# A change to a kernel

A Trainium2 kernel in Tile. Each change is traced through the code before it is run; then its result is given, and at the end why.

## The inputs

From the reference program:

~~~python
D_MODEL = 1024
BATCH = 1
SEQ = 256
DEPTH = 2
N_MIXERS = 2
N_POOL_LAYERS = (DEPTH + 1) // 2
N_MOBA_LAYERS = DEPTH // 2
POOL_WINDOWS = (2, 4, 8, 16)
N_POOL_GROUPS = len(POOL_WINDOWS)
POOL_GROUP = D_MODEL // N_POOL_GROUPS
HEAD_DIM = 64
N_HEADS = D_MODEL // HEAD_DIM
MOBA_BLOCK = 256
MOBA_TOPK = 3
Q_CHUNK = 128
NUM_BUCKETS = 32
MAX_DISTANCE = 1024
D_FF = 4 * D_MODEL
EPS = 1e-6
DEPTH_2 = 1
N_META = 16
GDN_HEADS = D_MODEL // 256
GDN_DK = 128
GDN_DV = 128
FOX_HEADS = D_MODEL // 128
FOX_DH = 64
D_MIX = GDN_HEADS * GDN_DV + FOX_HEADS * FOX_DH
CONV_K = 4
CHUNK = 64
BLOCK_Q = 128
D_FF_2 = -(-8 * D_MODEL // (3 * 256)) * 256
MASK_VALUE = -1e30
GDN_QKV = 2 * GDN_HEADS * GDN_DK + GDN_HEADS * GDN_DV
IN_SIZES = (GDN_HEADS * GDN_DK, GDN_HEADS * GDN_DK, GDN_HEADS * GDN_DV, GDN_HEADS * GDN_DV,
            GDN_HEADS, GDN_HEADS,
            FOX_HEADS * FOX_DH, FOX_HEADS * FOX_DH, FOX_HEADS * FOX_DH, FOX_HEADS)
D_IN = sum(IN_SIZES)
def setup_inputs(seed=0):
    out = dict(first_inputs(seed))
    for name, value in second_inputs(seed + 1).items():
        if name != "x":
            out[name + "_2"] = value
    return out
def setup_inputs(seed=0):
    import zlib
    import numpy as np
    out = dict(_drawn_inputs(seed))
    spreads = {}
    factors = {'norm_mix': 6.763,
     'norm_mlp': 3.533,
     'pool_scale': 3.283,
     'attn_norm_w_2': 3.532,
     'gdn_norm_w_2': 22.208,
     'ffn_norm_w_2': 12.621,
     'final_norm_w_2': 23.117,
     'fgate_b_2': 2.99}
    for name, (base, spread) in spreads.items():
        noise = np.random.default_rng([zlib.crc32(name.encode()), seed]).standard_normal(out[name].shape)
        drawn = base * np.exp(spread * noise) if base else spread * noise
        out[name] = __import__('jax').numpy.asarray(drawn.astype(out[name].dtype))
    for name, factor in factors.items():
        out[name] = (out[name] * factor).astype(out[name].dtype)
    return out
~~~

## The kernel

This version passes the check below. Parts that the changes do not touch are left out, as marked.

~~~python
import numpy as np
import concourse.bacc as bacc
import concourse.bass as bass
import concourse.tile as tile
from concourse import mybir
from concourse.bass_utils import run_bass_kernel_spmd
F32 = mybir.dt.float32
F32R = mybir.dt.float32r
I32 = mybir.dt.int32
AF = mybir.ActivationFunctionType
ALU = mybir.AluOpType
P = 128
D = 1024
KT = D // P
S = 256
NMETA = 16
T2 = NMETA + S
# ... lines 18 to 23 left out
GH = 4
# ... lines 25 to 29 left out
B_FIRST = 4 * 128
# ... lines 31 to 40 left out
C_FEAT = 0.6
T2K = 8
R_LEFT = 10
# ... lines 44 to 51 stand in the diff
F_INV = 6
R_INV = 1.6
S_AT, T_AT, V_AT = 1, 2, 3
# ... lines 55 to 63 left out
def shape_constants():
# ... lines 65 to 78 left out
    for g, w in enumerate(POOL_WINDOWS):
# ... lines 80 to 83 left out
        first = near / cnt[None, :] - own
        bd[:, B_FIRST + g * P:B_FIRST + (g + 1) * P] = first
        pooled1[0, g * S:g * S + P] = first.sum(0)
# ... lines 87 to 94 left out
    return np.eye(P, dtype=np.float32), bd, mk, onehot, pooled1
V_NMIX0, V_NMLP0, V_NMIX1, V_NMLP1, V_ATT, V_FFN, V_C = 0, 1, 2, 3, 4, 5, 6
V_B = 7
V_BG, V_POOL = 15, 16
def interleave(main, filler, ratio=None):
    owed = 0.0
    for r in main:
        owed += r if ratio is None else ratio
        while owed >= 1.0:
            owed -= 1.0
            next(filler, None)
    for _ in filler:
        pass
def filled(main, filler):
    owed = 0.0
    for r in main:
        owed += r
        while owed > 0:
            owed -= next(filler, owed)
    for _ in filler:
        pass
def costing(gen, cost):
    for _ in gen:
        yield cost
FIRST_STEPS = """
s101:mraw s001:mraw bn win2:acc s100:raw s000:raw wp:raw wph1 g2:split s00m0:acc ident s110:split s00m1
s10m0:acc g3 wpl1 win0:acc s11m0:mm s10m1 s00r win1:mm s010:split wph0 s00t s011:raw gate3 s111:mraw s10r g0:raw
gate2 s00c s01m0:tp phf1 phf2 wpl0 s10t phf0 s210:split s10c pst0 win3:tp pst1 phi1 plo1 phi0 s01m1 s11m1 pst2
s01r plo0 s211:mraw phf3 s11r pst3 phi3 g1 wu10 s01t s01c s300:split plo3 phi2 phf4 s11t s11c phf5 plo2 gate0
pst4 phf6 phf7 pst6 prod0:acc pst5 phi6 phi4 phi5 prod1:acc pst7 plo6 phi7 s21m0:acc plo4 s21m1 s21r po0 plo5
s301:split s21t tok0:mm:tp po3 po2 prod2:mm gate1 plo7 s21c po1 wuh10 tok1 prod3:acc sh0:raw tok2 tok3 po4 sh1
wul10 po5 tok4:tp:acc po6 tok5 add00 po7 s310:mraw add10 sq00 tok6 wu00 tok7 s30m0:acc add01 s30m1 add11 sq11
sq10 sq01 y1 col0 y2 s30r xn0v s30t s311:split wuh11 xn1v feat0:acc xn0a s30c feat1 feat2:mm feat3 col1 xn1a
mhf0 mhi0 s31m0:mm mhf1 mhi1 wuh00 sh2:mraw sh3 mlo0 up10 feat4:tp mlo1 wul11 up11 wul00 wuh01 s31m1 up00 feat5
wul01 col2 sh4:split s31r col3 mhf2 mhi2 s31t mlo2 s31c up01 mhf3 mhi3 up12 wu11 col4 mhf4 mlo3 mhi4 mlo4
feat6:tp sh5 up02 wu01 wuh12 wuh13 sh6:split col5 mhf5 wul12 feat7 mhi5 wul13 wuh02 mlo5 sh7 wul02 wuh03 up13
col6 up03 up14 mhf6 up15 col7 mhi6 mlo6 wul03 up04 mhf7 up05 wu21 up16 up06 mhi7 mlo7 up07 up17 wu20
"""
def build(tc, a, out):
    nc = tc.nc
    vec, act, pe, pool, sp = nc.vector, nc.scalar, nc.tensor, nc.gpsimd, nc.sync
    from contextlib import ExitStack
    ctx = ExitStack()
    with ctx:
        const = ctx.enter_context(tc.tile_pool(name="const", bufs=1))
# ... lines 140 to 142 left out
        work = ctx.enter_context(tc.tile_pool(name="work", bufs=2))
# ... lines 144 to 147 left out
        def acc_tile(name):
            return pacc.tile([P, 512], F32, tag="acc", name=name)
        def mm_tile(name):
            return pmm.tile([P, 512], F32, tag="mm", name=name)
# ... lines 152 to 163 left out
        def set_fences():
            fences[:] = [last_on(e) for e in (mybir.EngineType.DVE, mybir.EngineType.Activation)]
        def later():
            st = ExitStack()
            for f in fences:
                st.enter_context(tc.issue_after(f))
            return st
        class Chunk:
            def __init__(self, src, name, raw=None, spare=0, inmraw=0):
# ... lines 173 to 175 left out
                if raw is not None:
                    sp.dma_start(raw[2], src)
                    self.raw[0] = raw[2]
            def piece(self, i):
                if i not in self.pieces:
                    self.piece_hi(i)
                    self.piece_lo(i)
                return self.pieces[i]
            def load(self, c0):
                if c0 not in self.raw:
                    n = min(2048, self.src.shape[1] - c0)
                    self.raw[c0] = raw_piece(self.src[:, c0:c0 + n], f"{self.name}_r{c0}")
            def piece_hi(self, i):
                c0 = i // 2 * 2048
                self.load(c0)
                r = self.raw[c0][:, i % 2 * PIECE:(i % 2 + 1) * PIECE]
                if i < self.spare or i < self.inmraw:
                    if i < self.inmraw:
                        both = p1.tile([P, 2048], F32R, tag="mraw", name=f"{self.name}_m{i}", bufs=2)
                    else:
                        both = big_tile(f"{self.name}_p{i}", F32R)
                    hi, lo = both[:, :PIECE], both[:, PIECE:2 * PIECE]
                else:
                    hi = wsp.tile([P, PIECE], F32R, tag="whi", name=f"{self.name}_h{i}")
                    lo = wsp.tile([P, PIECE], F32R, tag="wlo", name=f"{self.name}_l{i}")
                self.pieces[i] = (hi, lo)
                with later():
                    act.activation(hi, r, AF.Copy)
            def piece_lo(self, i):
                hi, lo = self.pieces[i]
                r = self.raw[i // 2 * 2048][:, i % 2 * PIECE:(i % 2 + 1) * PIECE]
                with later():
                    vec.tensor_tensor(lo, r, hi.bitcast(F32), ALU.subtract)
# ... lines 209 to 212 left out
        def split_chunk(src, name, spare=0):
            return Chunk(src, name, spare=spare)
        def mm3(ps, l, r, first, last):
            pe.matmul(ps, l[0], r[0], start=first, stop=False)
# ... lines 217 to 228 left out
        def vcol(v):
            return vecs[:, v * KT:(v + 1) * KT]
        class InOrder:
            def __init__(self, pe):
                self.pe, self.last = pe, None
            def go(self, f, a, k):
                with ExitStack() as st:
                    if self.last is not None:
# ... lines 237 to 245 left out
        def rsqrt_guess(v, n, name, rows=P, scale=1.0):
            y = work.tile([P, n], F32, tag=f"rs_y{n}", name=f"{name}_y", bufs=4)[:rows]
            h = work.tile([P, n], F32, tag=f"rs_h{n}", name=f"{name}_h", bufs=2)[:rows]
            t = work.tile([P, n], F32, tag=f"rs_t{n}", name=f"{name}_t", bufs=2)[:rows]
            pool.tensor_tensor(y, v, halves_of[:rows, :n], ALU.pow)
            vec.tensor_scalar(h, v, -0.5 * scale, None, ALU.mult)
            return y, h, t
        def rsqrt_step(y, h, t, n, scale=1.0):
            if n == 1:
                vec.scalar_tensor_tensor(t, y, y, h, ALU.mult, ALU.mult)
            else:
                vec.tensor_tensor(t, y, y, ALU.mult)
# ... lines 258 to 266 stand in the diff
            t = work.tile([P, n], F32, tag=f"rs_t{n}", name=f"{name}_t", bufs=2)[:rows]
            vec.tensor_scalar(y.bitcast(I32), v.bitcast(I32), -0.5, RSQRT_MAGIC, ALU.mult, ALU.add)
            vec.tensor_scalar(h, v, -0.5, None, ALU.mult)
            for _ in range(3):
                y = rsqrt_step(y, h, t, n)
            return y
        def square_sum(src, ss, n, name, rows=P):
            sq = work.tile([P, 512], F32, tag="sq", name=f"{name}_sq{n}", bufs=1)
# ... lines 275 to 284 stand in the diff
            for n in range(2):
                c = slice(n * 512, (n + 1) * 512)
                vec.tensor_scalar(xn[:, c], xs[:, c], y, None, ALU.mult)
            return xn
        def sums_of(xs, name, rows=P):
            ss = ss_tile(name)
            for n in range(2):
                square_sum(xs[:, n * 512:(n + 1) * 512], ss, n, name, rows)
            return ss
        def transposed_h(xn, scale, shift, hi, lo, c0, name, rows=P):
            for g in range(2):
                tp = tp_tile(f"{name}_tp{g}")
                for k in range(4):
                    kt = 4 * g + k
                    pe.transpose(tp[:, k * P:k * P + rows], xn[:, kt * P:(kt + 1) * P], ident[:rows, :rows])
                modulated_group(tp, scale, shift, hi, lo, c0, g, name, rows)
        def pair_scaled(tp, scale, shift, kt, name, rows=P, eng=act):
            hf = work.tile([P, T2 + 4], F32, tag="prob", name=f"{name}_hf{kt}", bufs=4)[:, :T2]
            hf = hf[:, :2 * P].rearrange("p (k n) -> p k n", k=2)[:, :, :rows]
            for k in range(2):
                o, src = hf[:, k], tp[:, (kt + k) % 4 * P:(kt + k) % 4 * P + rows]
                col = slice(kt + k, kt + k + 1)
                if eng is vec:
                    vec.tensor_scalar(o, src, scale[:, col], shift[:, col], ALU.mult, ALU.add)
                elif shift is None:
                    act.activation(o, src, AF.Copy, scale=scale[:, col])
                else:
                    act.activation(o, src, AF.Identity, bias=shift[:, col], scale=scale[:, col])
            return hf
        def pair_split(hf, hi, lo, c0, kt, rows=P):
            ks = slice(kt, kt + 2)
            h_ap = hi[:, ks, c0:c0 + rows]
            vec.tensor_copy(h_ap, hf)
            vec.tensor_tensor(lo[:, ks, c0:c0 + rows], hf, h_ap.bitcast(F32), ALU.subtract)
        def modulated_group(tp, scale, shift, hi, lo, c0, g, name, rows=P):
            for kt in (4 * g, 4 * g + 2):
                pair_split(pair_scaled(tp, scale, shift, kt, name, rows), hi, lo, c0, kt, rows)
        def hl_tiles(name, n):
            hi = big_tile(f"{name}_hi", F32R)[:, :KT * n].rearrange("p (k n) -> p k n", k=KT)
            lo = big_tile(f"{name}_lo", F32R)[:, :KT * n].rearrange("p (k n) -> p k n", k=KT)
            return hi, lo
        p1ctx = ExitStack()
        ctx.callback(p1ctx.close)
        p1 = p1ctx.enter_context(tc.tile_pool(name="p1", bufs=1))
# ... lines 329 to 334 left out
        act.activation(cact, vcol(V_C), AF.Silu)
        act.activation(c32[:, :, 0], vcol(V_C), AF.Silu)
        modcol = [const.tile([P, 4 * KT], F32, name=f"modcol{i}") for i in range(2)]
        gates = {}
        COL_OF = {0: 0, 1: 1, 3: 2, 4: 3}
        def gate_tile(i, j):
            if (i, j) not in gates:
                gates[i, j] = p1.tile([P, D], F32, tag="gate", name=f"gate{i}{j}", bufs=2)
            return gates[i, j]
# ... lines 344 to 349 left out
        def column(i, s, kt, w):
            dst = column_of(i, s, kt)
            vec.tensor_tensor_reduce(out=w, in0=w, in1=crow, scale=1.0, scalar=bias_of(i, s, kt), op0=ALU.mult,
# ... lines 353 to 365 left out
        def gate_units(i, j):
            units = []
            for hf in range(2):
                st = {}
                def unit(q, hf=hf, st=st):
# ... lines 371 to 373 left out
                    if q == 0:
                        st["ac"] = t2k(f"macc{i}{j}{hf}")
                    ac = st["ac"]
                    for k in range(4):
                        kt = 4 * q + k
                        w = r[:, k * 512:(k + 1) * 512]
                        if kt == 0:
                            vec.tensor_scalar(ac, w, cact[:, kt:kt + 1], None, ALU.mult)
                        else:
                            vec.scalar_tensor_tensor(ac, w, cact[:, kt:kt + 1], ac, ALU.mult, ALU.add)
                    if q == 0:
                        return
                    def sums(ac=ac):
                        tp = tp_tile(f"mps{i}{j}{hf}")
                        pe.matmul(tp, ones, ac, start=True, stop=True)
# ... lines 389 to 391 left out
                    if delay[0]:
                        sums_due.append(sums)
# ... lines 394 to 399 left out
        def add_to_x(ps, tok, n, gate, ss, name):
            xs = x[:, tok, n * 512:(n + 1) * 512]
            if callable(gate):
                gate = gate()
            if gate is None:
                vec.tensor_tensor(xs, ps, xs, ALU.add)
            else:
                tmp = t2k(f"{name}_t")
                vec.tensor_tensor(tmp, ps, gate[:, n * 512:(n + 1) * 512], ALU.mult)
                vec.tensor_tensor(xs, tmp, xs, ALU.add)
# ... lines 410 to 417 stand in the diff
                if final is not None:
                    src = [big_tile(f"{name}_q{t}")[:, :D] for t in range(2)]
                xn = [big_tile(f"{name}_xn{t}")[:, :D] for t in range(2)]
                tps = [None, None]
                ys = {}
                def add(t, n):
                    c = slice(n * 512, (n + 1) * 512)
                    add_to_x(ac[t, n], t, n, gate, None, f"{name}{t}{n}")
                    if final is not None:
                        vec.tensor_tensor(src[t][:, c], x[:, t, c], final[:, c], ALU.mult)
                def squares(t, n):
                    c = slice(n * 512, (n + 1) * 512)
# ... lines 430 to 436 stand in the diff
                        r = work.tile([P, 1], F32, tag="ssv", name=f"{name}r{t}", bufs=4)
                        vec.tensor_scalar(v[:, 0:1], ss[t][:, 0:1], ss[t][:, 1:2], D * EPS, ALU.add, ALU.add)
# ... lines 439 to 449 stand in the diff
                    for kt in range(KT):
                        pe.transpose(tps[t][kt // 4][:, kt % 4 * P:(kt % 4 + 1) * P], xn[t][:, kt * P:(kt + 1) * P], ident)
                def scaled(t, kt):
                    return pair_scaled(tps[t][kt // 4], scale, shift, kt, f"{name}{t}")
                def split(hf, t, kt):
                    pair_split(hf, *h, c0 + t * P, kt)
# ... lines 456 to 527 stand in the diff
        inorder.__enter__()
        bands = big_tile("bands")[:, :B_N]
        sp.dma_start(bands, a["bands"])
        halves = [slice(hf * 512, (hf + 1) * 512) for hf in range(2)]
        def first_tile(where, name):
            if where == "split":
# ... lines 534 to 537 left out
        def pair_sums(ss, name):
            v = work.tile([P, 2], F32, tag="ssv2", name=f"{name}_v", bufs=2)
            for t in range(2):
                vec.tensor_scalar(v[:, t:t + 1], ss[t][:, 0:1], ss[t][:, 1:2], D * EPS, ALU.add, ALU.add)
            return v
        crp = [acc_tile(f"crow{hf}") for hf in range(2)]
        ones1p = [acc_tile(f"ones1p{hf}") for hf in range(2)]
        for ps, c0 in ((crp, 0), (ones1p, D)):
            for hf in range(2):
                pe.matmul(ps[hf], ones[:1], rows0[:1, c0 + hf * 512:c0 + (hf + 1) * 512], start=True, stop=True)
        ss = [sums_of(x[:, t], f"n0{t}") for t in range(2)]
        y0 = rsqrt_col(pair_sums(ss, "n0"), 2, "n0", scale=32.0)
        for hf, c in enumerate(halves):
            act.activation(crow[:, c], crp[hf], AF.Silu)
        ones1 = [t2k(f"ones1{hf}") for hf in range(2)]
        for hf in range(2):
            act.activation(ones1[hf], ones1p[hf], AF.Copy)
        steps = {}
        loaded = {}
        banks = {"acc": acc_tile, "mm": mm_tile, "tp": tp_tile}
# ... lines 558 to 560 left out
        HALVES = ((0, 0), (0, 1), (1, 0), (1, 1), (2, 1), (3, 0), (3, 1))
        sums32 = {}
        secr = {}
        def section_load(sec, hf, q, where):
            src = a["w_mods"][HALVES.index((sec, hf)), q]
            r = loaded[sec, hf, q] = first_tile(where, f"wms{sec}{hf}{q}")
            for k in range(2):
                sp.dma_start(r[k], src[:, k * 1024:(k + 1) * 1024])
        def section_product(sec, hf, q, where=None):
# ... lines 570 to 572 left out
            for k in range(4):
                rows = slice(32 * k, 32 * k + 32)
                pe.matmul(ps[rows], c32[:, 4 * q + k], r[k // 2][:, k % 2 * 512:(k % 2 + 1) * 512], start=q == 0,
                          stop=q == 1)
        def section_rows(sec, hf):
            t = secr[sec, hf] = t2k(f"secr{sec}{hf}")
            act.activation(t, sums32[sec, hf], AF.Copy)
# ... lines 580 to 583 left out
        def section_columns(sec, hf):
# ... lines 585 to 587 left out
            if s == 2:
                vec.tensor_tensor(gate[:, h4], col, vcol(V_BG)[:, h4], ALU.add)
                vec.tensor_tensor(gate[:, h4], gate[:, h4], vcol(V_POOL)[:, h4], ALU.mult)
# ... lines 591 to 598 left out
        def column_load(which, kt, where=None):
# ... lines 600 to 602 left out
        def pooling(o, l, g):
            band = bands[:, B_BAND + g * P:B_BAND + (g + 1) * P]
            first = bands[:, B_FIRST + g * P:B_FIRST + (g + 1) * P]
            prev = bands[:, B_PREV + g * PADW:B_PREV + (g + 1) * PADW]
            pe.matmul(o[:, :P], l[0], first, start=True, stop=True)
# ... lines 608 to 619 left out
        hfs = {}
# ... lines 621 to 643 left out
        gate = const.tile([P, KT], F32, name="gate0")
        g1 = {}
        xadd = {}
        ss = [ss_tile(f"pool{t}") for t in range(2)]
# ... lines 648 to 652 left out
        def pool_gated(kt):
            hfs[kt] = work.tile([P, T2 + 4], F32, tag="prob", name=f"pool_o{kt}", bufs=4)[:, :S]
# ... lines 655 to 670 left out
        ys = []
# ... lines 672 to 679 left out
        def normalize(t, eng):
            if t not in xn:
                xn[t] = big_tile(f"mlp0_xn{t}")[:, :D]
            if eng is vec:
                vec.tensor_scalar(xn[t][:, :512], x[:, t, :512], ys[0][:, t:t + 1], None, ALU.mult)
            else:
                act.activation(xn[t][:, 512:], x[:, t, 512:], AF.Copy, scale=ys[0][:, t:t + 1])
        def by_feature(kt, where=None):
# ... lines 688 to 691 left out
        mlp0_h = hl_tiles("mlp0", S)
        wus = [Chunk(a["w_up00"][c], f"wu0{c}", spare=(0, 4)[c]) for c in range(NUP)]
        ups = {}
        def mlp_scaled(kt):
            hfs[kt] = work.tile([P, T2 + 4], F32, tag="prob", name=f"mlp0_hf{kt}", bufs=4)[:, :S]
            act.activation(hfs[kt], xnT[kt // 2][:, kt % 2], AF.Identity,
                           bias=modcol[0][:, 2 * KT + kt:2 * KT + kt + 1], scale=modcol[0][:, 3 * KT + kt:3 * KT + kt + 1])
        def up_first_chunk(c, kt):
            for t in range(2):
                if kt == 0:
                    ups[c, t] = acc_tile(f"up0{c}{t}")
                hl = [p[:, kt, t * P:(t + 1) * P] for p in mlp0_h]
# ... lines 704 to 707 left out
        for sec, hf in HALVES:
# ... lines 709 to 718 left out
        for i in range(2):
            step(f"wph{i}", wp.piece_hi, i)
            step(f"wpl{i}", wp.piece_lo, i)
        for kt in range(KT):
# ... lines 723 to 726 left out
            if kt < 4:
                step(f"g{kt}", column_load, 0, kt)
                step(f"gate{kt}", gate_sum, kt)
# ... lines 730 to 735 left out
            step(f"mhi{kt}", to_hi, mlp0_h, kt)
            step(f"mlo{kt}", to_lo, mlp0_h, kt)
        for t in range(2):
# ... lines 739 to 741 left out
            step(f"xn{t}v", normalize, t, vec)
            step(f"xn{t}a", normalize, t, act)
        step("y1", norm_factors, True)
        step("y2", norm_factors, False)
        for c in range(NUP):
            for i in range(4):
                if i % 2 == 0:
                    step(f"wu{c}{i // 2}", wus[c].load, i * PIECE)
                step(f"wuh{c}{i}", wus[c].piece_hi, i)
                step(f"wul{c}{i}", wus[c].piece_lo, i)
            for kt in range(KT):
                step(f"up{c}{kt}", up_first_chunk, c, kt)
        wu02 = split_chunk(a["w_up_0"][0], "wu02")
        last_load = [None]
        def last_chunk(c0):
            wu02.load(c0)
# ... lines 758 to 760 left out
        for word in FIRST_STEPS.split():
            name, *where = word.split(":")
# ... lines 763 to 767 left out
        set_fences()
        pending = gate_units(0, 1) + pair_units(1, 0) + gate_units(1, 0) + pair_units(1, 1) + gate_units(1, 1)
        ride_after = []
        def ride(left):
            if len(pending) > left:
                with later(), tc.issue_after(ride_after[0]) if ride_after else ExitStack():
# ... lines 774 to 776 left out
        def ws_steps(w, h, ft, ps, c0=0, n=S, grain=4):
            for kt in range(KT):
                mm3(ps, w(ft * PIECE + kt * P, P), hl(h, kt, slice(c0, c0 + n)), kt == 0, kt == KT - 1)
                if (kt + 1) % grain == 0:
                    yield
# ... lines 782 to 791 stand in the diff
                pass
        def split_to(dst_hi, dst_lo, src):
            act.activation(dst_hi, src, AF.Copy)
            vec.tensor_tensor(dst_lo, src, dst_hi.bitcast(F32), ALU.subtract)
        def rows_steps(nchunk, chunk, aT, name, before_last, tiles=None, hold=False):
            tiles = tiles or (acc_tile, acc_tile)
            ac = {(t, n): tiles[t](f"{name}{t}{n}") for t in range(2) for n in range(2)}
            def one(j, w, k, t, n, kk):
                c = k * D + n * 512
                mm3(ac[t, n], aT(j, k, t), w(c, 512), j == 0 and k == 0, j == nchunk - 1 and k == kk - 1)
            for j in range(nchunk):
# ... lines 803 to 809 left out
                else:
                    for k in range(kk):
                        w.piece(k)
                    if before_last:
                        before_last()
                    def last(t):
# ... lines 816 to 822 stand in the diff
                        return ac, last(1)
                    yield from last(1)
            return ac
        def drain(gen):
            while True:
                try:
                    next(gen)
                except StopIteration as e:
                    return e.value
        def prefetch(w, n=4):
            def go():
                for i in range(n):
                    w.piece(i)
            return go
        def mlp(i, h, w0, wn, at, ahead=None):
            def act2(src, name):
                n = src.shape[1]
                r = t2k(f"{name}r")[:, :n]
                act.activation(r, src, AF.Relu)
# ... lines 842 to 854 left out
            def up_first():
                ab = a_tile(0)
                for t in range(2):
                    ps = mm_tile(f"up{i}0{t}")
                    token_major(w0, h, t * P, P, ps)
# ... lines 860 to 866 left out
            def up(j):
                w = ahead if i == 0 and j == NUP else split_chunk(a[f"w_up_{i}"][j - (1, NUP)[i == 0]], f"wu{i}{j}")
                ab = a_tile(j)
                for pr in range(2):
                    ps = mm_tile(f"up{i}{j}{pr}")
# ... lines 872 to 886 left out
            def chunk(j):
                at(j)
                nxt = max(j + 1, len(acts)) if j != 1 or i else 0
                if nxt < 8 and nxt not in acts:
                    acts[nxt] = up(nxt)
# ... lines 892 to 898 stand in the diff
            m = work.tile([P, 1], F32, tag="pmax", name=f"{name}_m", bufs=4)
            nm = work.tile([P, 1], F32, tag="pnmax", name=f"{name}_nm", bufs=4)
            sm = work.tile([P, 1], F32, tag="psum", name=f"{name}_s", bufs=4)
            rs = work.tile([P, 1], F32, tag="prs", name=f"{name}_rs", bufs=4)
            vec.tensor_tensor_reduce(out=p, in0=ps, in1=bias, scale=1.0, scalar=-3e38, op0=ALU.add, op1=ALU.max,
# ... lines 904 to 910 left out
        def rel_bias_vector():
            rb = t2k("rb")[:32, :NH]
            oh = t2k("oh")[:32, :384]
            sp.dma_start(rb, a["rel_bias"])
            sp.dma_start(oh, a["onehot"])
            ps = tp_tile("rbps")
            pe.matmul(ps[:NH, :384], rb, oh, start=True, stop=True)
            wv = t2k("wv")[:NH, :384]
            vec.tensor_copy(wv[:, :256], ps[:NH, :256])
            vec.memset(wv[:, 256:], NEG)
            sp.dma_start(toep, wv)
        def attention(i, h, w0, wn):
# ... lines 923 to 926 left out
            ohl = hl_tiles("att_o", S)
            toep_ap = toep[:, :]
            st = {}
            def values(w, t):
                ps = mm_tile(f"v0{t}")
                token_major(w, h, t * P, P, ps)
                act.activation(vt[:, t, :512], ps, AF.Copy)
            def quarter_values(w, q):
                ps = mm_tile(f"v1{q}")
# ... lines 936 to 942 left out
                act.activation(vt[:, :, c0:c0 + 256], ps.rearrange("p (t d) -> p t d", t=2), AF.Copy)
                riding()
            def project(w, half, which, pr):
                dst, sc = ((qT, 0.125), (kT, 1.0))[which]
                ps = mm_tile(f"qk{which}{half}{pr}")
                for q in range(2):
                    yield from costing(ws_steps(w, h, 2 * pr + q, ps[:, q * S:(q + 1) * S], grain=2), 0.64)
# ... lines 950 to 952 left out
                ride_after[:] = [last_on(mybir.EngineType.DVE)]
                act.activation(o4, p4[:, :, ::-1] if which == 0 else p4, AF.Copy, scale=sc)
# ... lines 955 to 959 left out
            def scores(pr):
                heads = (2 * pr, 2 * pr + 1)
                Ts, pss = [], []
                for hd in heads:
# ... lines 964 to 966 left out
                    Ts.append(T)
                    pss.append(tp_tile(f"s{hd}"))
                for t, o in ((0, 0), (1, P)):
                    n = P * (t + 1)
                    for e, ps in enumerate(pss):
                        rows = slice(64 * e, 64 * e + 64)
                        pe.matmul(ps[:, o:o + n], qT[rows, pr, t * P:(t + 1) * P], kT[rows, pr, :n],
                                  start=True, stop=True)
                for hd, T, ps in zip(heads, Ts, pss):
                    both = t2k(f"sm{hd}")
                    st[hd] = []
                    for t, o in ((0, 0), (1, P)):
                        n = P * (t + 1)
                        st[hd].append(softmax_rows(ps[:, o:o + n], T[:, 256 - n:], n, f"sm{hd}{t}", both[:, o:o + n]))
            def transposes(hd):
                pp = st[hd]
                tp = acc_tile(f"pt{hd}")
# ... lines 984 to 988 left out
                act.activation(pt, tp[:, :384], AF.Copy)
                st[hd] = pt
            def pv(pr):
                po = acc_tile(f"pv{pr}")
                pts = [st.pop(2 * pr + e) for e in range(2)]
                for b, c in ((0, slice(0, 2 * P)), (1, slice(P, 2 * P))):
                    for e in range(2):
                        hd = 2 * pr + e
                        src = pts[e][:, 0:2 * P] if b == 0 else pts[e][:, 2 * P:3 * P]
                        pe.matmul(po[64 * e:64 * e + 64, c], vt[:, b, hd * 64:(hd + 1) * 64], src, start=b == 0, stop=b == 1)
# ... lines 999 to 1003 left out
            def wo(j, t):
                if t == 0:
                    wos.append(split_chunk(a["w_o"][j], f"wo{j}", spare=3 * j))
                ts = slice(t * P, (t + 1) * P)
                if j == 0:
# ... lines 1009 to 1015 stand in the diff
                        yield 1.28
            events = []
            for pr in range(NH // 2):
# ... lines 1019 to 1024 left out
            def beside(steps):
                for cost in steps:
                    clock[0] += cost
                    while events and events[0][0] <= clock[0]:
                        _, _, f, n = events.pop(0)
                        f(n)
            def until_head(hd):
                while any(e[1] <= hd for e in events):
                    _, _, f, n = events.pop(0)
# ... lines 1034 to 1043 left out
            for steps in todo[:2]:
                for _ in steps:
                    pass
            for steps in todo[2:]:
                beside(steps)
            todo = all_projects(1)
            w1 = split_chunk(a["w_v"][1], "wv1")
            for steps in (todo[0], todo[1], quarter_values(w1, 0), todo[2], todo[3], quarter_values(w1, 1)):
                beside(steps)
            beside(wo(0, 0))
            wn.piece(0)
            wn.piece(1)
            steps = wo(1, 0)
            for k in range(4):
                until_head(9 + 2 * k)
                next(steps)
            next(steps, None)
# ... lines 1061 to 1065 left out
            last = next(i for i in reversed(nc.cur_bb.bb.instructions) if i.engine == mybir.EngineType.PE)
            def rest():
                for j in range(2):
                    steps = wo(j, 1)
                    while True:
                        with tc.issue_after(last):
                            try:
                                next(steps)
                            except StopIteration:
                                break
                        yield
            return wops, rest()
# ... lines 1078 to 1090 stand in the diff
            return row
        early = {}
        def meta(j):
            if j == 5:
                early["nf"] = wide_row(a["norm_final"], "nf")
                early["u"] = hl_tiles("u", T2)
                xm = big_tile("xm")[:NMETA, :D]
                sp.dma_start(xm, a["meta"])
                transposed_h(normed(xm, sums_of(xm, "um", NMETA), "um", NMETA), vcol(V_ATT), None, *early["u"], 0, "um",
                             NMETA)
        wfv = split_chunk(a["w_zv"][1], "wfv")
# ... lines 1102 to 1111 stand in the diff
        sp.dma_start(masks, a["masks"])
        triu = masks[:, M_TRIU:M_TRIU + P]
        gt = masks[:, M_GT:M_GT + P]
# ... lines 1115 to 1118 left out
        CH = [(0, NMETA), (NMETA, P), (NMETA + P, P)]
# ... lines 1120 to 1122 left out
        gv = vz[:, :4 * T2].rearrange("p (h n) -> p h n", h=4)
        fv = vz[:, 4 * T2:4 * T2 + 1024].rearrange("p (t d) -> p t d", t=2)
        zb = big_tile("gz")
# ... lines 1126 to 1135 stand in the diff
        sp.dma_start(wsr, a["w_small"])
        act.activation(wsh, wsr, AF.Copy)
        vec.tensor_tensor(wsl, wsr, wsh.bitcast(F32), ALU.subtract)
        grow = p2.tile([P, 16], F32, name="grow")
        sp.dma_start(grow, a["gate_consts"].partition_broadcast(P))
        ps = acc_tile("small")
        for kt in range(KT):
# ... lines 1143 to 1154 left out
        def gate_chain():
# ... lines 1156 to 1158 left out
            tp = acc_tile("smtp")[:, :48].rearrange("p (i n) -> p i n", i=3)
# ... lines 1160 to 1163 left out
            for i, n in ((slice(0, 1), NMETA), (slice(1, 3), P)):
# ... lines 1165 to 1181 left out
            fc = acc_tile("fc")
# ... lines 1183 to 1193 left out
        def conv_proj(chunk, dst, ci):
            w = split_chunk(a["w_in"][ci], f"wi{chunk}")
            for h in range(4):
                ps = mm_tile(f"cp{chunk}{h}")[:, :T2]
                yield from costing(ws_steps(w, u, h, ps, 0, T2, 2), 0.68)
# ... lines 1199 to 1202 left out
                act.activation(cb[:, 3:3 + T2], ps, AF.Copy)
                act.activation(y, ps, AF.Copy, scale=cw[:, 3:4])
# ... lines 1205 to 1208 left out
        hold = [big_tile(f"hold{i}")[:, :2048].rearrange("p (s h n) -> p s h n", s=4, h=GH) for i in range(2)]
# ... lines 1210 to 1456 left out
        def fox():
# ... lines 1458 to 1489 left out
            def pv(h):
# ... lines 1491 to 1495 left out
                def products(c, v, src, start, stop):
                    for e in range(2):
                        hs = slice((h - 1 + e) * 64, (h + e) * 64)
                        pe.matmul(po[64 * e:64 * e + 64, c], v[:, hs], src(*pts[e]), start=start, stop=stop)
# ... lines 1500 to 1523 left out
            for j in range(FH):
# ... lines 1525 to 1530 left out
                next(own, None)
            wz = split_chunk(a["w_zv"][0], "wz")
            wout0 = split_chunk(a["w_out"][1], "wout0")
            wouts.append(wout0)
            own = [delta_gate(wz, gnw, t, (mm_tile, acc_tile)[t](f"z{t}")) for t in range(2)]
            for n in range(8):
                yield next(own[n % 2])
                if n >= 6:
                    next(own[n % 2], None)
# ... lines 1540 to 1544 left out
            set_fences()
            for _ in range(8):
                next(wo)
                yield 1.28
        def urgent(gen):
            while True:
                with tc.high_priority():
                    try:
                        r = next(gen)
# ... lines 1554 to 1556 left out
        def early_gates():
            yield from gate_chain()
# ... lines 1559 to 1562 left out
        def rounds(fill, *gens):
            gens = list(gens)
            while gens:
                for g in list(gens):
                    if next(g, gens) is gens:
                        gens.remove(g)
                yield fill
        def gdn():
            yield F_KEYS
            yield from rounds(F_KEY, *(gdn_keys(i) for i in range(3)))
            yield from rounds(F_SYS, gdn_norms())
            yield from rounds(F_INV, *(gdn_system(i) for i in range(3)))
            def rest():
                yield from gdn_lengths()
                for _ in range(REST):
# ... lines 1578 to 1580 left out
                for i in range(3):
                    yield from gdn_values(i)
                yield from gdn_state(0)
            yield from rounds(R_INV, *(gdn_inverse(i) for i in range(3)), rest())
            state1, state2 = gdn_state(1), gdn_state(2)
            out1, out2 = gdn_out(1), gdn_out(2)
            for fill in F_ST1:
                next(state1)
                yield fill
            next(state2)
            next(out1)
            yield F_ST2[0]
            next(state2)
            yield F_ST2[1]
            next(out2)
            yield from until("z")
            next(out1)
            next(out2)
            yield F_ST2[2]
            next(out1)
            yield F_ST2[3]
            next(out2)
# ... lines 1603 to 1606 left out
        def mixed(j, k, t):
            src = out_tile(("ofox", "ogdn")[j])
            return src[:, 0, k, t * P:(t + 1) * P], src[:, 1, k, t * P:(t + 1) * P]
# ... lines 1610 to 1620 stand in the diff
        def swi(ps, name):
            sg = t4("tmp", name, 6).rearrange("p h n -> p (h n)")
            act.activation(sg[:, :S], ps[:, :S], AF.Silu)
            vec.tensor_tensor(sg[:, S:], sg[:, :S], ps[:, S:], ALU.mult)
            return sg[:, S:]
        def gate_up_first():
            w = wg0
            ab = fa_tile(0)
            for t in range(2):
                ps = mm_tile(f"gu0{t}")
                token_major(w, fh, t * P, P, ps)
# ... lines 1632 to 1638 left out
        def gate_up(j):
            w = split_chunk(a["w_gu"][j - 1], f"wgu{j}")
            ab = fa_tile(j)
            for ft in range(2):
                ps = mm_tile(f"gu{j}{ft}")
                for q in range(2):
                    weights_stationary(w, fh, 2 * ft + q, ps[:, q * S:(q + 1) * S])
# ... lines 1646 to 1653 left out
        ac = drain(rows_steps(NJ, fchunk, lambda j, k, t: (facts[j][:, 0, k, t * P:(t + 1) * P],
                                                           facts[j][:, 1, k, t * P:(t + 1) * P]), "fd", None))
        ss = [ss_tile(f"fd{t}") for t in range(2)]
        for t in range(2):
            for n in range(2):
                add_to_x(ac[t, n], t, n, None, ss[t], f"fd{t}{n}")
        for t in range(2):
            y = row_rstd(ss[t], f"fin{t}")
# ... lines 1662 to 1665 left out
def layout(inp):
# ... lines 1667 to 1677 left out
    def rowchunk(w, rows):
        k, n = w.shape
        return f(w.reshape(k // rows, rows // P, P, n).transpose(0, 2, 1, 3).reshape(k // rows, P, (rows // P) * n))
# ... lines 1681 to 1749 left out
~~~

## The check

Each version is built for the chip and then run in the instruction-level simulator with its race detector on. The run must end, and the outputs must be finite and agree with the reference within bounds. A version can fail by a data race, a semaphore race, a deadlock, NaN or inf, wrong values, a read of memory that it has not written, or a refusal by the build. The simulator fills memory that was never written with NaN and refuses most reads of bytes that still belong to an earlier tile. Tile gives a tile its slot at its first write; tiles of one tag take their slots in the order in which the code first writes them, while other ready work may be reordered; a deadlock over slots is found when the kernel is built.

## Change 1, to the kernel above

~~~diff
--- before.py
+++ after.py
@@ -44,8 +44,8 @@
 R_FROM = 4
 SHARE = 1
 NUP = 2
-R_HOLD = 6
-R_HOLDU = 7
+R_HOLD = 3
+R_REST = 8
 F_KEYS = 9
 F_KEY = 2
 F_SYS = 1
@@ -258,9 +258,12 @@
                 vec.tensor_tensor(t, t, h, ALU.mult)
             vec.scalar_tensor_tensor(y, t, 1.5 * scale, y, ALU.add, ALU.mult)
             return y
-        def rsqrt_col(v, n, name, rows=P, scale=1.0):
+        def rsqrt_col(v, n, name, rows=P, scale=1.0, beside=None):
             if n <= 2:
-                return rsqrt_step(*rsqrt_guess(v, n, name, rows, scale), n, scale)
+                guess = rsqrt_guess(v, n, name, rows, scale)
+                if beside:
+                    beside()
+                return rsqrt_step(*guess, n, scale)
             assert scale == 1.0
             y = work.tile([P, n], F32, tag=f"rs_y{n}", name=f"{name}_y", bufs=4)[:rows]
             h = work.tile([P, n], F32, tag=f"rs_h{n}", name=f"{name}_h", bufs=2)[:rows]
@@ -275,10 +278,10 @@
             act.activation(sq[:rows], src, AF.Square, accum_out=ss[:rows, n:n + 1])
         def ss_tile(name):
             return work.tile([P, 2], F32, tag="ss", name=f"{name}_ss", bufs=4)
-        def row_rstd(ss, name, rows=P):
+        def row_rstd(ss, name, rows=P, beside=None):
             v = work.tile([P, 1], F32, tag="ssv", name=f"{name}_v", bufs=4)
             vec.tensor_scalar(v[:rows], ss[:rows, 0:1], ss[:rows, 1:2], D * EPS, ALU.add, ALU.add)
-            return rsqrt_col(v[:rows], 1, name, rows, 32.0)
+            return rsqrt_col(v[:rows], 1, name, rows, 32.0, beside)
         def normed(xs, ss, name, rows=P):
             y = row_rstd(ss, name, rows)
             xn = big_tile(f"{name}_xn")[:rows, :D]
@@ -410,8 +413,8 @@
             if ss is not None:
                 square_sum(xs, ss, n, name)
         VA = {mybir.EngineType.DVE, mybir.EngineType.Activation}
-        def boundary(ac, gate, scale, shift, h, c0, name, final=None, ahead=None):
-            with tc.manual_schedule(engines=VA | {mybir.EngineType.PE} if ahead else VA):
+        def boundary(ac, gate, scale, shift, h, c0, name, ahead, final=None):
+            with tc.manual_schedule(engines=VA | {mybir.EngineType.PE}):
                 ss = [ss_tile(f"{name}{t}") for t in range(2)]
                 sq = [ss_tile(f"{name}q{t}") for t in range(2)] if final is not None else ss
                 src = [x[:, t] for t in range(2)]
@@ -430,7 +433,7 @@
                     square_sum(x[:, t, c], ss[t], n, f"{name}{t}")
                     if final is not None:
                         square_sum(src[t][:, c], sq[t], n, f"{name}q{t}")
-                def normalize(t):
+                def normalize(t, beside=None):
                     if final is not None:
                         z = work.tile([P, 1], F32, tag="y32", name=f"{name}y32{t}", bufs=4)
                         v = work.tile([P, 2], F32, tag="ssw", name=f"{name}w{t}", bufs=4)
@@ -439,11 +442,11 @@
                         vec.reciprocal(r, v[:, 0:1])
                         vec.tensor_scalar(v[:, 1:2], sq[t][:, 0:1], sq[t][:, 1:2], 1024.0, ALU.add, ALU.mult)
                         vec.tensor_scalar(v[:, 1:2], v[:, 1:2], r, D * EPS, ALU.mult, ALU.add)
-                        y = rsqrt_col(v, 2, f"{name}z{t}")
+                        y = rsqrt_col(v, 2, f"{name}z{t}", beside=beside)
                         vec.tensor_scalar(z, y[:, 0:1], y[:, 1:2], 1024.0, ALU.mult, ALU.mult)
                         ys[t] = y[:, 0:1]
                     else:
-                        z = row_rstd(ss[t], f"{name}{t}")
+                        z = row_rstd(ss[t], f"{name}{t}", beside=beside)
                     vec.tensor_scalar(xn[t][:, :512], src[t][:, :512], z, None, ALU.mult)
                     act.activation(xn[t][:, 512:], src[t][:, 512:], AF.Copy, scale=z)
                     tps[t] = [tp_tile(f"{name}_tp{t}{g}") for g in range(2)]
@@ -456,72 +459,69 @@
                 def products(n):
                     for _ in range(n):
                         next(ahead[0], None)
-                def order_u():
-                    for kt in range(0, KT, 2):
-                        split(scaled(0, kt), 0, kt)
-                    normalize(1)
-                    for kt in range(0, KT, 2):
-                        split(scaled(1, kt), 1, kt)
-                    set_fences()
-                    with later():
-                        for t in range(2):
-                            vec.tensor_scalar(x[:, t], src[t], ys[t], 32.0, ALU.mult, ALU.mult)
                 add(0, 0)
                 squares(0, 0)
                 add(0, 1)
                 squares(0, 1)
-                if ahead:
-                    w = ahead[1]
-                    if final is not None:
-                        products(R_HOLDU)
-                        w.piece_hi(3)
-                        add(1, 0)
-                        add(1, 1)
-                        normalize(0)
-                        squares(1, 0)
-                        squares(1, 1)
+                w = ahead[1]
+                if final is not None:
+                    products(R_REST + 1)
+                    normalize(0)
+                    products(5)
+                    w.piece_hi(3)
+                    add(1, 0)
+                    hfs = [scaled(0, kt) for kt in (0, 2)]
+                    squares(1, 0)
+                    add(1, 1)
+                    squares(1, 1)
+                    split(hfs[0], 0, 0)
+                    split(hfs[1], 0, 2)
+                    hfs = [scaled(0, kt) for kt in (4, 6)]
+                    products(4)
+                    def beside():
                         w.piece_lo(3)
-                        products(8)
-                        order_u()
-                        return h
+                        products(2)
+                    normalize(1, beside)
+                    split(hfs[0], 0, 4)
+                    split(hfs[1], 0, 6)
+                    products(4)
+                elif w is not None:
                     products(R_HOLD)
                     w.piece_hi(2)
                     normalize(0)
                     products(8)
                     w.piece_lo(2)
-                    split(scaled(0, 0), 0, 0)
-                    split(scaled(0, 2), 0, 2)
-                    hf = scaled(0, 4)
-                    hf2 = scaled(0, 6)
+                    for kt in range(0, KT, 2):
+                        split(scaled(0, kt), 0, kt)
                     w.piece_hi(3)
                     add(1, 0)
                     squares(1, 0)
-                    split(hf, 0, 4)
-                    split(hf2, 0, 6)
                     add(1, 1)
                     squares(1, 1)
                     w.piece_lo(3)
                     normalize(1)
-                    for kt in range(0, KT, 2):
-                        split(scaled(1, kt), 1, kt)
-                    set_fences()
-                    return h
-                normalize(0)
-                add(1, 0)
-                split(scaled(0, 0), 0, 0)
-                squares(1, 0)
-                add(1, 1)
-                hf1 = scaled(0, 2)
-                squares(1, 1)
-                split(hf1, 0, 2)
-                hf = scaled(0, 4)
-                hf2 = scaled(0, 6)
-                split(hf, 0, 4)
-                normalize(1)
-                split(hf2, 0, 6)
+                else:
+                    products(R_REST - 1)
+                    normalize(0)
+                    products(1)
+                    add(1, 0)
+                    hfs = [scaled(0, kt) for kt in (0, 2)]
+                    squares(1, 0)
+                    split(hfs[0], 0, 0)
+                    split(hfs[1], 0, 2)
+                    add(1, 1)
+                    hf = scaled(0, 4)
+                    squares(1, 1)
+                    split(hf, 0, 4)
+                    hf = scaled(0, 6)
+                    normalize(1, lambda: split(hf, 0, 6))
                 for kt in range(0, KT, 2):
                     split(scaled(1, kt), 1, kt)
-            set_fences()
+                set_fences()
+                if final is not None:
+                    with later():
+                        for t in range(2):
+                            vec.tensor_scalar(x[:, t], src[t], ys[t], 32.0, ALU.mult, ALU.mult)
             return h
         inorder = tc.manual_schedule(engines={mybir.EngineType.SP, mybir.EngineType.DVE, mybir.EngineType.Activation,
                                               mybir.EngineType.Pool, mybir.EngineType.PE})
@@ -782,10 +782,10 @@
         def weights_stationary(w, h, ft, ps, c0=0, n=S):
             for _ in ws_steps(w, h, ft, ps, c0, n):
                 pass
-        def tm_steps(w, h, tok0, m, ps):
+        def tm_steps(w, h, tok0, m, ps, grain=2):
             for kt in range(KT):
                 mm3(ps, hl(h, kt, slice(tok0, tok0 + m)), w(kt * 512, 512), kt == 0, kt == KT - 1)
-                if kt % 2:
+                if (kt + 1) % grain == 0:
                     yield
         def token_major(w, h, tok0, m, ps):
             for _ in tm_steps(w, h, tok0, m, ps):
@@ -816,7 +816,7 @@
                         for n in range(2):
                             for k in range(kk):
                                 one(j, w, k, t, n, kk)
-                                if k % 2:
+                                if k % 2 or t:
                                     yield j
                     yield from last(0)
                     if hold:
@@ -892,7 +892,7 @@
                 return split_chunk(a["w_down"][i, j], f"wd{i}{j}", spare=(4, 2)[i] if j == 7 else 0), 4
             return drain(rows_steps(8, chunk, lambda j, k, t: (acts[j][:, 0, k, t * P:(t + 1) * P],
                                                                acts[j][:, 1, k, t * P:(t + 1) * P]),
-                                    f"dn{i}", prefetch(wn, (4, 3)[i]), hold=i > 0))
+                                    f"dn{i}", prefetch(wn, (4, 3)[i]), hold=True))
         def softmax_rows(ps, bias, n, name, p=None):
             if p is None:
                 p = work.tile([P, T2 + 4], F32, tag="prob", name=f"{name}_p", bufs=4)[:, :n]
@@ -1009,7 +1009,7 @@
                     for n in range(2):
                         wops[t, n] = (mm_tile, acc_tile)[t](f"wo{t}{n}")
                 for m in range(8):
-                    k, n = (m // 2, m % 2) if j else (m % 4, m // 4)
+                    k, n = (m // 2, m % 2) if j and t == 0 else (m % 4, m // 4)
                     mm3(wops[t, n], hl(ohl, 4 * j + k, ts), wos[j](k * D + n * 512, 512), j == 0 and k == 0,
                         j == 1 and k == 3)
                     if m % 2:
@@ -1078,13 +1078,13 @@
         def mods(i, which):
             return [modcol[i][:, c * KT:(c + 1) * KT] for c in (2 * which + 1, 2 * which)]
         wv0 = split_chunk(a["w_v"][0], "wv0")
-        ac = mlp(0, mlp0_h, None, wv0, lambda j: rel_bias_vector() if j == 1 else None, wu02)
-        h = boundary(ac, lambda: gates[0, 1], *mods(1, 0), hl_tiles("att1", S), 0, "att1")
+        ac, rest = mlp(0, mlp0_h, None, wv0, lambda j: rel_bias_vector() if j == 1 else None, wu02)
+        h = boundary(ac, lambda: gates[0, 1], *mods(1, 0), hl_tiles("att1", S), 0, "att1", (rest, None))
         wu1 = Chunk(a["w_up0"], "wu10", inmraw=2)
         ac, rest = attention(1, h, wv0, wu1)
         while len(pending) > 4:
             ride(4)
-        h = boundary(ac, lambda: gates[1, 0], *mods(1, 1), hl_tiles("mlp1", S), 0, "mlp1", ahead=(rest, wu1))
+        h = boundary(ac, lambda: gates[1, 0], *mods(1, 1), hl_tiles("mlp1", S), 0, "mlp1", (rest, wu1))
         def wide_row(src, name):
             row = big_tile(name)[:, :D]
             sp.dma_start(row, src.partition_broadcast(P))
@@ -1102,10 +1102,19 @@
         ac, rest = mlp(1, h, wu1, wfv, meta)
         u = uhi, ulo = early["u"]
         fvp = mm_tile("fvm")[:NMETA]
+        fvps = []
         def ahead():
             yield from rest
-            yield from tm_steps(wfv, u, 0, NMETA, fvp)
-        boundary(ac, lambda: gates[1, 1], vcol(V_ATT), None, u, NMETA, "u", early["nf"], ahead=(ahead(), wfv))
+            meta = tm_steps(wfv, u, 0, NMETA, fvp, 1)
+            for _ in range(6):
+                yield next(meta)
+            fvps.append(mm_tile("fv0"))
+            first = tm_steps(wfv, u, NMETA, P, fvps[0], 1)
+            for _ in range(4):
+                yield next(first)
+            yield from meta
+            yield from first
+        boundary(ac, lambda: gates[1, 1], vcol(V_ATT), None, u, NMETA, "u", (ahead(), wfv), early["nf"])
         p1ctx.close()
         p2 = ctx.enter_context(tc.tile_pool(name="p2", bufs=1, reuse_waits="tile"))
         masks = p2.tile([P, M_N], F32, name="masks")
@@ -1126,10 +1135,10 @@
         zg = zb[:, :1024].rearrange("p (t h d) -> p t h d", t=2, h=GH)
         fvm = zb[:NMETA, 1024:1536]
         act.activation(fvm, fvp, AF.Copy)
+        fvps.append(mm_tile("fv1"))
+        token_major(wfv, u, NMETA + P, P, fvps[1])
         for t in range(2):
-            ps = mm_tile(f"fv{t}")
-            token_major(wfv, u, NMETA + t * P, P, ps)
-            act.activation(fv[:, t], ps, AF.Copy)
+            act.activation(fv[:, t], fvps[t], AF.Copy)
         wsr = row272("wsr")[:, :KT * 16]
         wsh = p2.tile([P, GH * P], F32R, tag="tmp", name="wsh", bufs=6)[:, :KT * 16]
         wsl = p2.tile([P, GH * P], F32R, tag="tmp", name="wsl", bufs=6)[:, :KT * 16]
@@ -1610,11 +1619,11 @@
         wg0 = split_chunk(a["w_gu0"], "wgu0")
         wouts = []
         wo = rows_steps(2, lambda j: (split_chunk(a["w_out"][0], "wout1", spare=3) if j else wouts[0], 4), mixed, "wout",
-                        prefetch(wg0), (mm_tile, acc_tile))
+                        prefetch(wg0), (mm_tile, acc_tile), hold=True)
         with tc.manual_schedule(engines={mybir.EngineType.PE}):
             filled(urgent(gdn()), fox())
-        ac = drain(wo)
-        fh = boundary(ac, None, vcol(V_FFN), None, hl_tiles("f", S), 0, "f")
+        ac, rest = drain(wo)
+        fh = boundary(ac, None, vcol(V_FFN), None, hl_tiles("f", S), 0, "f", (rest, None))
         NJ = DFF2 // 256
         def fa_tile(j):
             return big_tile(f"fa{j}", F32R)[:, :1024].rearrange("p (s k n) -> p s k n", s=2, k=2)
~~~

### Trace

1. Hunks in order.
 - Constants: `R_HOLD` 6→3, `R_HOLDU` removed, `R_REST = 8` added.
 - `rsqrt_col` and `row_rstd` take a `beside` callback, run between guess and step.
 - `boundary` always orders PE, DVE and Activation, and takes `ahead` as a pair. Its three branches are rewritten (tags "prob", "tp", big tiles, `whi`/`wlo`).
 - `tm_steps` gets `grain`. `last(t)` yields at every k for t=1.
 - `mlp` holds always.
 - `wo(1, 1)` changes its k/n order.
 - The att1, mlp1 and u calls pass the pair by position. `ahead()` interleaves `fvm` and `fv0`, and `fv1` follows.
 - The `wout` rows are held and passed to boundary "f".

2. Held tail. `last(1)` runs n in 0..1 and k in 0..3 (kk is 4), with `if k % 2 or t: yield j` after each `one`, so it makes 8 yields. Eight `next` calls issue all eight mm3, because each yield comes after its product. `last(0)` still yields on odd k only. `drain` returns the StopIteration value, which under `hold` is `(ac, last(1))`; both unpackings fit. The closure's `w` and `j` stay at the last chunk.

3. Att1 and f take the `else` branch: `products(R_REST - 1)` is 7, then `normalize(0)`, then `products(1)`, making 8. Only then does `add(1, 0)` read ac[1,0]. The first four products complete n=0 and the next four complete n=1, so both banks are stopped before they are read. Could `add(1, 1)` see a bank whose stop is never traced? No, product 8 is traced before it.

4. Could `normalize(0)` in att1 deadlock? Product 8 (n=1, k=3) stands behind the transposes on PE and holds piece 3 of wd07, a big tile since spare is 4. The transposes need xn0, another big tile. Live there are four pieces, the act tile of chunk 7 and perhaps one more, and xn0 makes about seven. The number of big slots is in left-out lines. Attention keeps h (2), the q, k and v tiles, att_o (2) and up to three wo1 pieces, which suggests at least eight. No cycle appears on the printed lines. In "f" the wout1 spares (3), ofox and ogdn plus xn0 give six.

5. tp slots. `tps[1]` is written inside `normalize(1)`. Its two tiles may need the slots of `tps[0]`, whose readers are `scaled(0, 0..6)` on Activation. In the else branch `hf = scaled(0, 6)` is issued before `normalize(1, ...)`. In the final branch `hfs = [scaled(0, kt) for kt in (4, 6)]` is too. In the elif branch all four splits come before. Activation never waits on a later PE instruction here.

6. The lambda: `lambda: split(hf, 0, 6)` runs while hf is the kt=6 tile, since nothing rebinds it. `rsqrt_col` calls it for n=1, so kt 6 and 7 of token tile 0 are written exactly once. The kt=4 split was made with the earlier hf before rebinding.

7. "prob" has 4 buffers. Final branch: pairs 0, 2, 4 and 6 take four slots. The pairs for t=1 start after the splits of 4 and 6 are traced. At most two are unsplit when a new pair begins, so there is no cycle.

8. mlp1 branch. `rest()` gives 4+4 yields. `products(3)` covers j=0 with m=0..5, k = m%4. Then `w.piece_hi(2)` writes a `whi` tile (i=2 is past inmraw=2). Which `whi` tiles are live? wo0 has h0..h3 and wo1 has h3 (spare 3), so at least five slots are needed, because wo(1,0) needed h3 before rest. If there are exactly five, does h2 of wu1 find a free one? Product m=4 is the last reader of wo0 piece 0 and m=5 of piece 1, both within three yields. So one slot frees before the transposes, and `piece_hi(3)` can take the other. `piece_lo(2)` comes after `products(8)`, by which time 11 calls have covered all 8 yields; the default of `next(..., None)` absorbs the surplus.

9. `wo(1, 1)` order: k=m%4, n=m//4. Start is only at j=0, k=0 and stop at j=1, k=3. Each (k, n) appears once for either order, so sums and flags stand. The t=0 order, needed by `until_head`, keeps its old form.

10. u boundary counts. `products(9)`: 8 finish rest, and the ninth issues meta kt=0. `products(5)`: meta kt 1..5. That matches `range(6)`. Weight pieces read are kt//2 = 0..2, prefetched by `(4, 3)[i]` = 3. The meta columns of u come from `transposed_h` at j=5.

11. Next `products(4)`: first is fv0 with kt 0..3, reading u columns 16..143. Are those written? `split(hfs[0], 0, 0)` and `split(hfs[1], 0, 2)` write kt 0..3 immediately before. `beside`: `w.piece_lo(3)`, then two calls give meta kt 6 and 7, reading piece 3, whose hi came from `w.piece_hi(3)` earlier. Then splits 4 and 6, and `products(4)` gives first kt 4..7. Total calls 9+5+4+2+4 = 24 = 8+8+8. The last call issues kt 7, with stop at `kt == KT - 1`. Nothing is left untraced.

12. `whi` there: wd17 pieces 2 and 3 (spare 2) plus wfv 0..2 make five. `piece_hi(3)` follows all rest products in code, so a slot is released by PE work ahead of it.

13. PSUM: fvp and fv0 are separate mm tiles, hence separate banks, so each `start` clears only its own bank's bits even while the two groups interleave (the Trainium skill's PSUM page gives the 2 KiB bank × quadrant zero region). If there are two mm slots, fv1 reuses fvp's. The reader `act.activation(fvm, fvp, AF.Copy)` is traced before `token_major(..., fvps[1])`, so no cycle. fvps[0] and [1] are read in matching order into `fv[:, t]`.

14. `beside` in the n=2 path: y and h are held while piece_lo runs on DVE, and no other rsqrt is traced between. `ys[t]` keeps two of the four rs_y2 buffers until the final x scaling, which still follows `set_fences()`. The local `meta` in `ahead` shadows only inside the generator. New operands are of the old kinds and engines.

15. In "f", fox takes eight `next(wo)` steps of the first chunk, whose loop the diff leaves alone. The drain then runs last(0) and returns the pair. ac[0,*] are mm tiles and ac[1,*] acc tiles, and no other writer stands before the adds.

16. Weighing: every producer precedes its consumer in the new orders and the counts cover all the yields. The riskiest new access is fv0 reading freshly split u columns, closed by the splits before `products(4)`. The residual risk is a slot deadlock through the unseen number of big or `whi` slots. The forecast is a pass.

Verdict before the run: it passes the check (chance of passing: 86 in 100).

### Result

The version passed the check.

## Why change 1 passed

A near version read memory that it had not written, or went out of bounds:

~~~text
RuntimeError: Attempt to read data for sbuf tensor wfv_l3_5586 (id: 909) accessed memory that's potentially conflicting with
  - wd17_l2_5441 (line 200, 
~~~

From that version to this one:

~~~diff
--- before.py
+++ after.py
@@ -478,9 +478,12 @@
                     split(hfs[1], 0, 2)
                     hfs = [scaled(0, kt) for kt in (4, 6)]
-                    products(6)
-                    normalize(1, lambda: w.piece_lo(3))
                     products(4)
+                    def beside():
+                        w.piece_lo(3)
+                        products(2)
+                    normalize(1, beside)
                     split(hfs[0], 0, 4)
                     split(hfs[1], 0, 6)
+                    products(4)
                 elif w is not None:
                     products(R_HOLD)
~~~

The weak place is the last weight piece of `wfv` in the final branch of `boundary`. `ahead()` yields 8 products of `rest`, meta kt 0 to 5, four of `first`, then meta kt 6 and 7, then the last four of `first`. `tm_steps` reads `w(kt * 512, 512)` from 1024-wide pieces, so meta kt 6 and 7 are the first readers of piece 3.

After `products(R_REST + 1)` and `products(5)`, 14 calls are spent. `products(4)` therefore stops after `first` kt 0 to 3, which need only pieces 0 and 1 and the splits already traced. In `beside`, `w.piece_lo(3)` comes before `products(2)`, the two calls that first read piece 3; `first` kt 6 and 7 read it again in the last `products(4)`.

The near version called `products(6)` first, so meta kt 6 and 7 read `wfv_l3` before `piece_lo(3)` wrote it. The message names exactly that tile, in bytes that conflict with `wd17_l2`, an earlier `wlo` tile. The rule is the stated check: the simulator refuses most reads of bytes that still belong to an earlier tile.

The near version also had its last `products(4)`, `first` kt 4 to 7, ahead of `split(hfs[0], 0, 4)` and `split(hfs[1], 0, 6)`; its run stopped on another tile, so that effect is not run. Here those splits come first.

On a chip. No chip run of this version is shown, and a pass in the simulator leaves that open.

The trace in hindsight. The forecast was right. Steps 10 and 11 decided it: 9+5+4+2+4 = 24 calls against 8+8+8 yields, with `w.piece_lo(3)` ahead of the two calls for meta kt 6 and 7, and the splits of 4 and 6 ahead of the last four. Step 16 ranked the split u columns as riskiest; the near run failed on `wfv_l3`, which step 11 had closed. Step 12 followed only `whi`, while the near message concerns `wlo`. Steps 4, 8 and 12 rested on left-out slot counts, and step 15 on partly left-out `fox` lines; the pass settles that none of these deadlocks in the build.

To carry over. When matmul steps from an interleaved generator are drawn by count between the writes of their operands, number every yield and check that each weight half and each activation slice is written in code order before the call that first reads it.
